# A change to a kernel

A Trainium2 kernel in raw Bass. Each change is traced through the code before it is run; then its result is given, and at the end why.

## The inputs

From the reference program:

~~~python
D_MODEL = 1024
BATCH = 1
SEQ = 256
DEPTH = 2
HGRN_HEADS = 4
HGRN_HEAD_DIM = 128
HGRN_WIDTH = HGRN_HEADS * HGRN_HEAD_DIM
HGRN_CHUNK = 64
SB_HEADS = 8
SB_HEAD_DIM = 64
SB_WIDTH = SB_HEADS * SB_HEAD_DIM
SB_BLOCK = 128
FFN_DIM = 3584
N_EXPERTS = 8
TOP_K = 2
RMS_EPS = 1e-6
IN_WIDTH = 4 * HGRN_WIDTH + 3 * SB_WIDTH + 2 * D_MODEL
GRID_W = 64
CTX_LEN = 256
HEAD_DIM = 64
MIX_WIDTH = D_MODEL
GROUP_WIDTH = MIX_WIDTH // 2
N_Q_HEADS = GROUP_WIDTH // HEAD_DIM
N_KV_HEADS = N_Q_HEADS // 4
KV_WIDTH = N_KV_HEADS * HEAD_DIM
HYENA_WIDTH = GROUP_WIDTH
HYENA_ORDER = 2
HYENA_SHORT_CONV = 3
HYENA_EMB = 33
HYENA_HIDDEN = 64
HYENA_DECAY_TARGET = 1e-2
HYENA_SHORT_DECAY_PCT = 0.3
HYENA_LONG_DECAY_PCT = 1.5
Q_BLOCK = 128
WINDOW = 128
NA_ROWS = 8
NA_COLS = 16
ROPE_THETA = 10000.0
EPS = 1e-6
NEG_INF = -1e30
N_EVEN = (DEPTH + 1) // 2
N_ODD = DEPTH // 2
EVEN_SPLITS = (GROUP_WIDTH, KV_WIDTH, KV_WIDTH, (HYENA_ORDER + 1) * HYENA_WIDTH, GROUP_WIDTH, HYENA_WIDTH)
def setup_inputs(seed=0):
    out = dict(first_inputs(seed))
    for name, value in second_inputs(seed + 1).items():
        if name != "x":
            out[name + "_2"] = value
    return out
def setup_inputs(seed=0):
    import zlib
    import numpy as np
    out = dict(_drawn_inputs(seed))
    spreads = {}
    factors = {'hgrn_lb_logits': 2.962,
     'hgrn_out_norm': 2.982,
     'glob_q_norm_2': 8.0,
     'glob_k_norm_2': 8.0,
     'hy_conv_b_2': 2.693,
     'win_q_norm_2': 8.0,
     'win_k_norm_2': 8.0,
     'win_sink_2': 8.0,
     'nat_q_norm_2': 8.0,
     'nat_k_norm_2': 8.0,
     'nat_rpb_2': 38.292}
    for name, (base, spread) in spreads.items():
        noise = np.random.default_rng([zlib.crc32(name.encode()), seed]).standard_normal(out[name].shape)
        drawn = base * np.exp(spread * noise) if base else spread * noise
        out[name] = jnp.asarray(drawn.astype(out[name].dtype))
    for name, factor in factors.items():
        out[name] = (out[name] * factor).astype(out[name].dtype)
    return out
~~~

## The kernel

This version passes the check below. Parts that the changes do not touch are left out, as marked.

~~~python
from contextlib import ExitStack
import numpy as np
import concourse.bass as bass
from concourse import mybir
F32 = mybir.dt.float32
F32R = mybir.dt.float32r
BF16 = mybir.dt.bfloat16
I32 = mybir.dt.int32
ACT = mybir.ActivationFunctionType
ALU = mybir.AluOpType
AX = mybir.AxisListType
P = 128
D = 1024
KD = D // P
S = 256
# ... lines 16 to 45 left out
K_EPS = K_LOW + 64
# ... lines 47 to 98 left out
def two_blocks(nc, panels, x_in, ctx_in, consts_in, small_in, dft_in, decay_in, pos_in, w1_in, w2_in, w3_in,
               skip_in, rpb_in, out):
    stack = ExitStack()
    with stack:
# ... lines 103 to 105 left out
        def sem(name):
            if name not in sems:
                sems[name] = stack.enter_context(nc.semaphore(name))
            return sems[name]
# ... lines 110 to 122 left out
        proj = sb("proj", 26 * 512)
# ... lines 124 to 170 left out
        def squares(j):
# ... lines 172 to 181 left out
        STEPS = E * FSTEP
        def first_of(s):
            return 3 * s - 1 if s else 0
        def wide_low(p, a, b):
            s = p % RING
            return ring_low[:, s * PW + a:s * PW + b]
        h3 = hT[:, :].rearrange("p (k n) -> p k n", k=KD)
        y3 = yT[:, :].rearrange("p (k n) -> p k n", k=KD)
        x3 = xT[:, :].rearrange("p (k n) -> p k n", k=KD)
        c3 = cT[:, :].rearrange("p (k n) -> p k n", k=KD)
        ones1 = cst[:, K_ONE:K_ONE + 1]
        eps1 = cst[:, K_EPS:K_EPS + 1]
        def ada(layer, a, b):
            return ada_both[:, 48 * layer + a:48 * layer + b]
        def final_squares(j):
            return hT[:, j * 512:(j + 1) * 512]
        def ada_rows(j):
# ... lines 199 to 204 stand in the diff
        O_high = (over("O_high_0", at_proj, (C_HU + 8) * 512, PW), over("O_high_1", at_proj, C_HU * 512, PW))
        def y_high(k):
            return Y_high[:, k * 512:(k + 1) * 512]
        def K(at, n=P):
            return cst[:, at:at + n]
        def bank(b, n=1):
            return ps[:, b:b + n, :].rearrange("p b n -> p (b n)")
        def slot(p, a, b):
            s = p % RING
            return ring[:, s * PW + a:s * PW + b]
        def qk_chunks(layer):
            if layer == 0:
                return [(C_Q + c, 512, 0, True) for c in range(4)] + [(C_K, 512, 1, True)]
            return ([(C_Q + c, S, 2, True) for c in range(4)] + [(C_K, 512, 3, True)]
                    + [(C_NQ + c, S, 4, False) for c in range(4)] + [(C_NK + c, 512, 5, False) for c in range(4)])
        def padded(c, half):
            if half == 0:
# ... lines 222 to 224 left out
        def attention_units(layer):
# ... lines 226 to 246 left out
                    v=lambda n: proj[:, (C_NV + 2 * (h // 4)) * 512 + n * S + (h % 4 // 2) * P:][:, 0:P],
                    mask=arena[:, (h * 2 + qt) * S:(h * 2 + qt + 1) * S].rearrange("p (r c) -> p r c", r=4)[:, :, ::-1],
                    gate=proj[r, (C_HG + c) * 512 + qt * P:][:, 0:P],
                    y=yT[r, (4 + c) * 512 + qt * P:][:, 0:P]))
            if layer == 0:
                for c in range(4):
                    for half in range(2):
                        for stream in range(2):
                            for qt in range(2):
                                gqa(c, half, qt, stream, "plain")
            else:
                for c in range(4):
                    for half in range(2):
                        for qt in range(2):
                            gqa(c, half, qt, 0, "window")
                for h in range(8):
                    for qt in range(2):
                        neighbour(h, qt)
# ... lines 265 to 271 stand in the diff
        def qk_root(i):
            return arena[:, 9216:9728] if i % 2 else rstd[:, :]
        def probs(layer, i):
            return arena[:, (6144 if layer else 0) + (i % 3) * 520:][:, 0:520]
        def probsT(layer, i):
            return arena[:, (7704 if layer else 4096) + (i % 2) * 512:][:, 0:512]
        def scores_sb(i):
            return hT[:, (i % 2) * 520:(i % 2) * 520 + 520]
        hN = yT[:, 0:2048]
        SEL = arena[:, 4096:6144]
        slot_weight = rt[:, 384:392]
        crowded = stack.enter_context(nc.sbuf_tensor("crowded", [1, 1], I32))
        block = stack.enter_context(nc.Block())
        LANDED = [sem(f"panel_landed_{s}") for s in range(RING)]
        DONE = sem("panels_multiplied")
        def split(t, p, a, b):
            s = p % SPLIT
            return t[:, s * PW + a:s * PW + b]
# ... lines 290 to 318 left out
        def _(pe):
# ... lines 320 to 342 left out
            def mean_square(j, b):
                pe.wait_ge(sem("pair_squared"), nth(pe, "pair_squared"))
                for c in range(2):
                    last = mm(bank(b)[:, 0:S], K(K_1024), squares(j)[:, c * S:(c + 1) * S],
# ... lines 347 to 737 left out
                def step(ex, f, i=0):
                    s = ex * FSTEP + f
                    if f == 0:
                        pe.wait_ge(sem("tokens_split"), ex + 1)
                    if f == FSTEP - 1 and ex < E - 1:
                        gather(ex + 1)
                    if ex == 0 and f == 1:
                        pe.wait_ge(sem("slot_weights_copied"), 2)
                    up(ex, s, 0, i)
                    if s:
                        turn(s - 1, i)
                    if f == 2 and ex:
                        scatter(ex - 1, (2, 3))
                    up(ex, s, 4, i)
                    if f == 1 and ex:
                        pe.wait_ge(sem("rows_split"), ex)
                        scatter(ex - 1, (0, 1))
                    if f == 1:
                        zero(4)
                        zero(5)
                    if s:
                        down(s - 1, i)
# ... lines 760 to 790 left out
            def hyena_filters():
# ... lines 792 to 799 left out
                def energy(o):
                    pe.wait_ge(sem("taps_squared"), nth(pe, "taps_squared"))
                    if o:
                        pe.wait_ge(sem("taps_root_ready"), 1)
# ... lines 804 to 806 left out
                def spectrum(o):
                    pe.wait_ge(sem("taps_combined"), nth(pe, "taps_combined"))
                    if o:
                        pe.wait_ge(sem("filter_spectrum_ready"), 1)
                    for m in range(2):
                        for cs in range(2):
                            for tb in range(2):
                                last = mm(bank(4 + 2 * m + cs),
                                          arena[:, 4096 + cs * 512 + tb * S + m * P:][:, 0:P],
                                          proj[:, COMBINED[o] + cs * 1024 + tb * 512:][:, 0:512], tb == 0, tb == 1)
                    last.then_inc(sem("spectrum_sum"), 1)
# ... lines 818 to 826 left out
                pe.wait_ge(sem("filter_hidden_ready"), nth(pe, "filter_hidden_ready"))
                mm(bank(3)[0:64, 0:S], proj[0:64, 2880:2944], h1, True, True).then_inc(sem("filter_hidden_sum"), 1)
                pe.wait_ge(sem("context_squared"), 1)
                for k in range(KD):
                    last = mm(bank(1)[:, 0:S], K(K_1024), hT[:, 2048 + k * S:2048 + (k + 1) * S], k == 0, k == KD - 1)
                pe.wait_ge(sem("filter_hidden_ready"), nth(pe, "filter_hidden_ready"))
                pe.wait_ge(sem("filter_tables_landed"), 16 * 4)
                taps(0)
                for j in range(4):
                    pe.wait_ge(sem("pair_squared"), nth(pe, "pair_squared"))
                    for c in range(2):
                        last = mm(bank(2)[:, 0:S], K(K_1024), final_squares(j)[:, c * S:(c + 1) * S],
                                  j == 0 and c == 0, j == 3 and c == 1)
                last.then_inc(sem("mean_square_ready"), 1)
                pe.wait_ge(sem("taps_ready"), nth(pe, "taps_ready"))
                taps(1)
                energy(0)
# ... lines 844 to 851 stand in the diff
                    return y_parts[:, k, a:b], h_parts[:, k, a:b]
                def swap(i):
                    pe.wait_ge(sem("qk_normed"), qk_done[0] + i + 1)
                    if i >= 2:
                        pe.wait_ge(sem("qk_swap_taken"), 5 * layer + i - 1)
                    c = chunks[i][0]
                    mm(bank(6 + i % 2)[:, 0:S], K(K_SWAP), proj[:, c * 512:c * 512 + S], True, True) \
                        .then_inc(sem("qk_swapped"), 1)
                def mean_square(i):
                    n = chunks[i][1]
                    if i >= 2:
                        pe.wait_ge(sem("qk_root_ready"), qk_done[0] + i - 1)
                    pe.wait_ge(sem("qk_squared"), nth(pe, "qk_squared"))
                    mm(bank(4 + i % 2)[:, 0:n], K(K_BD), qk_square(i)[:, 0:n], True, True) \
                        .then_inc(sem("qk_mean_square"), 1)
                for p in range(IN2):
                    q = at[0]
                    at[0] += 1
                    if layer == 0 and p < 2:
                        if p == 0:
                            pe.wait_ge(sem("wide_panel_split"), nth(pe, "wide_panel_split", 2))
                        else:
                            pe.wait_ge(sem("taps_root_ready"), 2)
                    else:
                        pe.wait_ge(sem("wide_panel_split"), nth(pe, "wide_panel_split"))
                    W2 = lambda a, b: (N_high[p % 2][:, a:b], wide_low(q, a, b))
                    b = 2 * (p % 2)
                    if p >= 2:
                        pe.wait_ge(sem("pair_copied"), nth(pe, "pair_copied"))
                    wide = layer == 0 or p in (2, 5, 6)
                    n = 512 if wide else S
                    if p == 0:
                        for k in range(KD):
                            pe.wait_ge(sem("h_mod_split"), nth(pe, "h_mod_split", 2 - layer))
                            for m in range(2):
                                last = mm3(bank(b + m)[:, 0:n], W2(k * 256 + m * P, k * 256 + (m + 1) * P),
# ... lines 888 to 893 stand in the diff
                        for tb in range(4):
                            for k in range(KD):
                                last = mm3(bank(b, 2)[:, tb * S:(tb + 1) * S], X(k, tb * P, (tb + 1) * P),
                                           W2(k * 256, (k + 1) * 256), k == 0, k == KD - 1)
                    elif p == 2:
                        for k in range(KD):
                            mm3(bank(b), W2(k * 256, k * 256 + P), X(k, 0, 512), k == 0, k == KD - 1)
                        for tb in range(4):
                            for k in range(KD):
                                last = mm3(bank(b + 1)[:, tb * P:(tb + 1) * P], X(k, tb * P, (tb + 1) * P),
                                           W2(k * 256 + P, (k + 1) * 256), k == 0, k == KD - 1)
                    else:
                        for m in range(2):
                            for k in range(KD):
                                last = mm3(bank(b + m)[:, 0:n], W2(k * 256 + m * P, k * 256 + (m + 1) * P),
                                           X(k, 0, n), k == 0, k == KD - 1)
                    last.then_inc(DONE, 1)
# ... lines 911 to 917 stand in the diff
                            mean_square(i)
                qk_done[0] += len(chunks)
                pe.wait_ge(sem("pair_copied"), nth(pe, "pair_copied", 2))
                pe.wait_ge(sem("qk_done"), nth(pe, "qk_done"))
            def hyena():
                nat = yT[:, :]
                for j in range(8):
                    part, tb = j // 4, j % 4
                    if j == 0:
                        pe.wait_ge(sem("short_conv_done"), nth(pe, "short_conv_done"))
                    if j >= 2:
                        pe.wait_ge(sem("natural_copied"), nth(pe, "natural_copied"))
                    for c in range(4):
                        last = nc.tensor.transpose(bank(j % 2)[:, c * P:(c + 1) * P],
                                                   proj[:, (C_HU + part * 4 + c) * 512 + tb * P:][:, 0:P], K(K_ID))
                    last.then_inc(sem("natural_ready"), 1)
                pe.wait_ge(sem("natural_copied"), nth(pe, "natural_copied", 2))
                def spectrum(s):
                    z = nat[:, s * 1024:(s + 1) * 1024]
                    for m in range(2):
                        for cs in range(2):
                            for tb in range(2):
                                last = mm(bank(4 * s + 2 * m + cs),
                                          arena[:, 4096 + cs * 512 + tb * S + m * P:][:, 0:P],
                                          z[:, tb * 512:(tb + 1) * 512], tb == 0, tb == 1)
                        last.then_inc(sem("z_spectrum_ready"), 1)
                def inverse(o, s):
                    pe.wait_ge(sem("y_spectrum_ready"), nth(pe, "y_spectrum_ready"))
                    Y = hT[:, s * 2048:(s + 1) * 2048]
                    if o == 0:
                        for tb in range(2):
                            for j in range(4):
                                kc, cs = j // 2, j % 2
                                last = mm(bank(4 * s + tb), arena[:, 5120 + cs * 512 + kc * S + tb * P:][:, 0:P],
                                          Y[:, j * 512:(j + 1) * 512], j == 0, j == 3)
                    else:
                        for c in range(4):
                            for j in range(4):
                                kc, cs = j // 2, j % 2
                                last = mm(bank(4 * s + c // 2)[:, (c % 2) * S:(c % 2 + 1) * S],
                                          Y[:, j * 512 + c * P:j * 512 + (c + 1) * P],
                                          arena[:, 5120 + cs * 512 + kc * S:][:, 0:S], j == 0, j == 3)
                    last.then_inc(sem("hyena_inverse_ready"), 1)
                spectrum(0)
                spectrum(1)
                inverse(0, 0)
                inverse(0, 1)
                for s in range(2):
                    pe.wait_ge(sem("hyena_z_ready"), nth(pe, "hyena_z_ready"))
                    spectrum(s)
# ... lines 968 to 1018 left out
            def out2(layer):
# ... lines 1020 to 1028 left out
                        last.then_inc(DONE, 1)
                        continue
                    q = at[0]
                    at[0] += 1
                    if j:
                        pe.wait_ge(sem("out_panel_split"), j)
                    for i, m in ([(i, m) for i in range(KD) for m in range(2)] if j == 0 else
                                 [(i, m) for m in range(2) for i in range(KD)]):
                        if j == 0 and m == 0:
                            pe.wait_ge(sem("out_chunk_split"), i + 1)
                        k = Y_FIRST[i]
                        a, b = k * 256 + m * P, k * 256 + (m + 1) * P
                        last = mm3(bank(2 * j + m), (O_high[j % 2][:, a:b], wide_low(q, a, b)),
                                   (y_high(k), y_parts[:, k, :]), i == 0, i == KD - 1)
                    last.then_inc(DONE, 1)
                    if j:
                        mean_square_both(j - 1)
                if layer == 0:
# ... lines 1047 to 1055 stand in the diff
                out2(layer)
        @block.scalar
        def _(act):
            chain = [0]
            def step(ins):
                chain[0] += 1
                ins.then_inc(sem("scalar_steps"), 1)
                act.wait_ge(sem("scalar_steps"), chain[0])
            def f(o, i, fn, **kw):
                return nc.scalar.activation(o, i, fn, **kw)
            panel = [0]
            def multiplied(k):
                panel[0] += k
                act.wait_ge(DONE, panel[0])
            def square_pair(j, first=False):
                if first:
                    act.wait_ge(sem("inputs_landed"), 48)
                else:
                    act.wait_ge(sem("x_part"), nth(act, "x_part"))
                f(squares(j).rearrange("p (k n) -> p k n", k=2), x3[:, 2 * j:2 * j + 2, :], ACT.Square) \
# ... lines 1076 to 1081 left out
            def norm_root(n, b=0):
                act.wait_ge(sem("mean_square_ready"), nth(act, "mean_square_ready"))
                f(rstd[:, 0:n], bank(b)[:, 0:n], ACT.Sqrt, bias=eps1).then_inc(sem("root_ready"), 1)
# ... lines 1085 to 1178 left out
            def hgrn(layer):
# ... lines 1180 to 1183 left out
                def forget_log():
                    act.wait_ge(sem("forget_abs_ready"), nth(act, "forget_abs_ready"))
                    step(f(e0, e0, ACT.Exp))
                    if layer == 1:
                        step(f(lbs[:, 4:8], lbs[:, 4:8], ACT.Exp))
                        step(f(lbs[:, 4:8], lbs[:, 4:8], ACT.Ln, bias=ones1))
                    f(e0, e0, ACT.Ln, bias=ones1).then_inc(sem("forget_log_ready"), 1)
# ... lines 1191 to 1193 left out
                def bounded_log():
# ... lines 1195 to 1198 left out
                    f(e1, e1, ACT.Ln, bias=ones1).then_inc(sem("forget_log_ready"), 1)
# ... lines 1200 to 1207 left out
                def hgrn_root():
                    act.wait_ge(sem("hgrn_mean_square_ready"), nth(act, "hgrn_mean_square_ready"))
                    f(E[1], bank(2, 2), ACT.Sqrt, bias=eps1).then_inc(sem("hgrn_root_ready"), 1)
                return forget_log, hgrn_key, bounded_log, level, hgrn_square, hgrn_root
            def stick():
# ... lines 1213 to 1216 left out
                def stick_log(g):
# ... lines 1218 to 1221 left out
                    f(L, L, ACT.Ln, bias=ones1).then_inc(sem("stick_log_ready"), 1)
# ... lines 1223 to 1288 left out
                def step(ex, fs, i=0):
                    s = ex * FSTEP + fs
                    p = first_of(s + 1)
                    if fs == 1 and ex:
                        rows(ex - 1)
                    high(p, i)
                    if fs == FSTEP - 1 and ex < E - 1:
                        tokens_high(ex + 1)
                    if s:
                        hidden_high(s - 1, i)
                    if s < STEPS - 1:
                        high(p + 1, i)
                    act.wait_ge(DONE, i * 6 + (p0 + first_of(s) + 2))
                    f(sg[s % 2], bank(s % 2)[:, 0:S], ACT.Silu).then_inc(sem("moe_gate"), 1)
                    if s < STEPS - 1:
                        high(p + 2, i)
# ... lines 1305 to 1321 left out
            for layer in range(2):
# ... lines 1323 to 1341 left out
                else:
# ... lines 1343 to 1345 left out
                    for tb in range(2):
                        ins = f(rt[:, 16 + 8 * tb:24 + 8 * tb], rt[:, 8 * tb:8 * tb + 8], ACT.Exp,
                                bias=rt[:, 34 + tb:35 + tb])
# ... lines 1349 to 1368 left out
            def modulated_high(layer):
                for k, s in ([(k, s) for k in range(KD) for s in range(2)] if layer == 0 else
                             [(k, s) for s in range(2) for k in range(KD)]):
                    act.wait_ge(sem("h_scaled"), nth(act, "h_scaled"))
                    f(y_parts[:, k, s * S:(s + 1) * S], h3[:, k, s * S:(s + 1) * S], ACT.Identity,
                      bias=ada(layer, 2 * k + s, 2 * k + s + 1)).then_inc(sem("h_mod_high"), 1)
            def hyena_filters():
                def hidden(n):
                    act.wait_ge(sem("filter_phase_ready"), nth(act, "filter_phase_ready"))
                    f(proj[0:64, 2304 + 256 * n:2560 + 256 * n], proj[0:64, 2944:3200], ACT.Sin) \
                        .then_inc(sem("filter_hidden_ready"), 1)
                def final_square(j):
                    act.wait_ge(sem("x_part"), nth(act, "x_part"))
                    f(final_squares(j).rearrange("p (k n) -> p k n", k=2), x3[:, 2 * j:2 * j + 2, :], ACT.Square) \
                        .then_inc(sem("pair_squared"), 1)
                def taps_square(o):
                    act.wait_ge(sem("taps_ready"), nth(act, "taps_ready"))
                    if o:
                        act.wait_ge(sem("taps_energy_ready"), 1)
# ... lines 1388 to 1396 stand in the diff
                narrow_part(panel[0], 0)
                hidden(0)
                act.wait_ge(sem("context_landed"), 16)
                f(hT[:, 2048:4096], cT[:, :], ACT.Square).then_inc(sem("context_squared"), 1)
                norm_root(S)
                hidden(1)
                for j in range(4):
                    final_square(j)
                taps_square(0)
                act.wait_ge(sem("mean_square_ready"), nth(act, "mean_square_ready"))
                f(rstd[:, 0:S], bank(2)[:, 0:S], ACT.Sqrt, bias=eps1)
                f(rstd[:, S:512], bank(1)[:, 0:S], ACT.Sqrt, bias=eps1).then_inc(sem("root_ready"), 1)
                taps_root(0)
                taps_square(1)
                modulated_high(0)
                taps_root(1)
            def narrow_part(p0, p):
# ... lines 1414 to 1419 left out
            def project2(layer):
                p0 = panel[0]
                chunks = qk_chunks(layer)
                squares, _ = qk_turns(layer)
                def square(i):
                    c, n = chunks[i][0:2]
                    f(qk_square(i)[:, 0:n], proj[:, c * 512:c * 512 + n], ACT.Square).then_inc(sem("qk_squared"), 1)
                def root(i):
                    if i >= 2:
                        act.wait_ge(sem("qk_normed"), qk_done[0] + i - 1)
                    act.wait_ge(sem("qk_mean_square"), nth(act, "qk_mean_square"))
                    n = chunks[i][1]
                    f(qk_root(i)[:, 0:n], bank(4 + i % 2)[:, 0:n], ACT.Sqrt, bias=eps1).then_inc(sem("qk_root_ready"), 1)
                for p in range(IN2):
                    multiplied(1)
                    if p + 2 < IN2:
                        narrow_part(p0, p + 2)
                    b = 2 * (p % 2)
                    wide = layer == 0 or p in (2, 5, 6, 7, 8)
                    o = proj[:, 2 * p * 512:(2 * p + 2) * 512]
                    i = bank(b, 2)
                    if not wide:
                        o = o.rearrange("q (a n) -> q a n", a=2)[:, :, 0:S]
                        i = i.rearrange("q (a n) -> q a n", a=2)[:, :, 0:S]
                    f(o, i, ACT.Silu if p >= 9 else ACT.Copy).then_inc(sem("pair_copied"), 1)
                    for c in range(len(chunks)):
                        if squares[c] == p:
# ... lines 1447 to 1452 stand in the diff
                qk_done[0] += len(chunks)
            def hyena():
                nat = yT[:, :]
                for j in range(8):
                    act.wait_ge(sem("natural_ready"), nth(act, "natural_ready"))
                    f(nat[:, j * 512:(j + 1) * 512], bank(j % 2), ACT.Copy).then_inc(sem("natural_copied"), 1)
                act.wait_ge(sem("qk_done"), 1)
                for half in range(2):
                    k = proj[half * 64:half * 64 + 64, C_K * 512:(C_K + 1) * 512]
                    f(K_STACK[half][0:64], k, ACT.Copy)
                    f(K_STACK[half][64:128], k, ACT.Copy).then_inc(sem("qk_parts_high"), 1)
                for c in range(4):
                    for half in range(2):
                        f(Q_STACK[2 * c + half][0:64], proj[half * 64:half * 64 + 64, (C_Q + c) * 512:(C_Q + c + 1) * 512],
                          ACT.Copy).then_inc(sem("qk_parts_high"), 1)
            def out_split_high():
                def panel_high(j):
# ... lines 1470 to 1491 left out
            def attend(layer):
# ... lines 1493 to 1501 left out
                for i in range(n + 2):
                    if i < n:
# ... lines 1504 to 1507 left out
                        if u["kind"] != "plain":
# ... lines 1509 to 1517 left out
                            f(pr[:, 0:w], scores_sb(i)[:, 0:w], ACT.Exp, bias=nm, accum_out=acc) \
                                .then_inc(sem("probs_scaled_exp"), 1)
                        else:
                            nth(act, "scores_ready")
                            act.wait_ge(sem("max_ready"), nth(act, "max_ready"))
                            f(pr[:, 0:u["keys"]], bank(b + i % 2)[:, 0:u["keys"]], ACT.Exp, bias=nm, scale=0.125,
# ... lines 1524 to 1532 left out
            hyena_filters()
            for layer in range(2):
# ... lines 1535 to 1537 left out
                project2(layer)
# ... lines 1539 to 1583 left out
        def _(dve):
            chain = [0]
            def step(ins):
                chain[0] += 1
                ins.then_inc(sem("vector_steps"), 1)
                dve.wait_ge(sem("vector_steps"), chain[0])
# ... lines 1590 to 1602 left out
            def root():
                dve.wait_ge(sem("root_ready"), nth(dve, "root_ready"))
                step(V.reciprocal(rstd[:, 0:S], rstd[:, 0:S]))
# ... lines 1606 to 1689 left out
            def hgrn(layer):
# ... lines 1691 to 1753 left out
                def hgrn_normed():
                    dve.wait_ge(sem("hgrn_root_ready"), nth(dve, "hgrn_root_ready"))
                    step(V.reciprocal(lf, lf))
# ... lines 1757 to 1902 left out
            step(V.reciprocal(rt[:, 38:40], rt[:, 36:38]))
# ... lines 1904 to 1958 left out
                def step(ex, f, i=0):
                    s = ex * FSTEP + f
                    p = first_of(s + 1)
                    if f == 1 and ex:
                        split_rows(ex - 1)
                    low(p, i)
                    if f == FSTEP - 1 and ex < E - 1:
                        tokens_low(ex + 1)
                    if s:
                        hidden_low(s - 1, i)
                    if f == 2 and ex:
                        add_rows(ex - 1, (2, 3))
                    if s < STEPS - 1:
                        low(p + 1, i)
                    if f == 1 and ex:
                        add_rows(ex - 1, (0, 1))
                    dve.wait_ge(sem("moe_gate"), i * 2 + (s + 1))
                    V.tensor_tensor(hb[s % 2], sg[s % 2], bank(s % 2)[:, 256:512], ALU.mult) \
                        .then_inc(sem("moe_hidden"), 1)
                    if s < STEPS - 1:
                        low(p + 2, i)
# ... lines 1980 to 2034 left out
            def hyena_filters():
# ... lines 2036 to 2039 left out
                    if n:
                        dve.wait_ge(sem("filter_hidden_ready"), 1)
                    step(V.tensor_scalar(arg, bank(3)[0:64, 0:S], sml[0:64, S_HYP + n:S_HYP + n + 1],
                                         sml[0:64, S_HYP + 2:S_HYP + 3], ALU.add, ALU.mult))
                    step(V.tensor_scalar(turn, arg, 1.0 / (2 * PI), None, ALU.mult))
                    step(V.tensor_scalar(turn, turn, 12582912.0, None, ALU.add))
                    step(V.tensor_scalar(turn, turn, 12582912.0, None, ALU.subtract))
                    for part in (6.28125, 0.0019350051879882812, 3.019916050561733e-07):
                        step(V.scalar_tensor_tensor(arg, turn, -part, arg, ALU.mult, ALU.add))
                    signal(V.tensor_scalar(arg, arg, 3.1415925, -3.1415925, ALU.min, ALU.max), "filter_phase_ready")
                def taps(o):
                    dve.wait_ge(sem("filter_taps_sum"), nth(dve, "filter_taps_sum"))
                    dve.wait_ge(sem("filter_tables_landed"), 16 * 4)
                    for tb in range(2):
                        d = proj[:, 8192 + tb * 512:8192 + (tb + 1) * 512].unsqueeze(1).to_broadcast([P, 2, 512])
                        step(V.tensor_tensor(TAPS[o][:, tb * 1024:(tb + 1) * 1024].rearrange("p (d n) -> p d n", d=2),
                                             ps[:, 4 + 2 * tb:6 + 2 * tb, :], d, ALU.mult))
# ... lines 2057 to 2063 stand in the diff
                        dve.wait_ge(sem("taps_combined"), 2)
# ... lines 2065 to 2071 stand in the diff
                narrow_part(panel[0], 1)
                hidden(0)
                narrow_part(panel[0], 0)
                hidden(1)
                root()
                for k in range(KD):
                    ins = V.scalar_tensor_tensor(x3[:, k, :], x3[:, k, :], sml[:, S_FIN + k:S_FIN + k + 1],
                                                 rstd[:, 0:S], ALU.mult, ALU.mult)
                    if k % 2:
                        signal(ins, "x_part")
                taps(0)
                taps(1)
                dve.wait_ge(sem("root_ready"), nth(dve, "root_ready"))
# ... lines 2085 to 2097 stand in the diff
                                            ada(layer, 16, 32).rearrange("p (c s) -> p c s", s=2), 1.0, g,
                                            ALU.add, ALU.mult))
            def scale(layer):
                dve.wait_ge(sem("context_landed"), 16)
                for k in range(KD):
                    for s, src in enumerate((x3, c3)):
                        V.scalar_tensor_tensor(h3[:, k, s * S:(s + 1) * S], src[:, k, :],
                                               ada_a[:, 2 * k + s:2 * k + s + 1], rstd[:, s * S:(s + 1) * S],
                                               ALU.mult, ALU.mult).then_inc(sem("h_scaled"), 1)
            def modulated_low(layer, k, s):
                dve.wait_ge(sem("h_mod_high"), nth(dve, "h_mod_high"))
                a = slice(s * S, (s + 1) * S)
# ... lines 2110 to 2116 stand in the diff
                    for s, src in enumerate((x3, c3)):
                        r = rstd[:, s * S:(s + 1) * S]
                        step(V.reciprocal(r, r))
                        for k in range(KD):
                            V.scalar_tensor_tensor(h3[:, k, s * S:(s + 1) * S], src[:, k, :],
                                                   ada_a[:, 2 * k + s:2 * k + s + 1], r,
                                                   ALU.mult, ALU.mult).then_inc(sem("h_scaled"), 1)
                            if k:
                                modulated_low(1, k - 1, s)
                        modulated_low(1, KD - 1, s)
                chunks = qk_chunks(layer)
                squares, swaps = qk_turns(layer)
# ... lines 2129 to 2134 stand in the diff
                    for i in range(len(chunks)):
                        if squares[i] == p:
                            qk_norm(chunks, i)
                    if layer == 0 and 5 <= p < 11:
                        dve.wait_ge(sem("pair_copied"), p - 1)
                        short_conv(2 * (p - 5))
                        short_conv(2 * (p - 5) + 1)
                announce("qk_done")
                dve.wait_ge(sem("pair_copied"), IN2 * (layer + 1))
                if layer == 0:
                    announce("short_conv_done")
            def short_conv(j):
                hu = proj[:, (C_HU + j) * 512:(C_HU + j + 1) * 512]
                t = arena[:, 8192 + (j % 2) * 512:8704 + (j % 2) * 512]
                src, dst = (a.rearrange("p (s t) -> p s t", s=2) for a in (hu, t))
                w = lambda n: sml[:, S_CW + 3 * j + n:S_CW + 3 * j + n + 1]
                step(V.tensor_scalar(dst, src, w(1), sml[:, S_CB + j:S_CB + j + 1], ALU.mult, ALU.add))
# ... lines 2152 to 2161 left out
            def qk_norm(chunks, i):
# ... lines 2163 to 2166 left out
                step(V.reciprocal(r, r))
# ... lines 2168 to 2177 left out
            def hyena():
                dve.wait_ge(sem("natural_copied"), nth(dve, "natural_copied", 8))
                nat = yT[:, :]
                for o in range(2):
                    for s in range(2):
                        Y = hT[:, s * 2048:(s + 1) * 2048]
                        for m in range(2):
                            dve.wait_ge(sem("z_spectrum_ready"), nth(dve, "z_spectrum_ready"))
                            T = lambda cs: arena[:, ((o * 2 + m) * 2 + cs) * 512:][:, 0:512]
# ... lines 2187 to 2231 left out
            def attend(layer):
# ... lines 2233 to 2240 left out
                for i in range(n + 4):
# ... lines 2242 to 2261 left out
                    if 1 <= i <= n:
# ... lines 2263 to 2266 left out
                        step(V.reciprocal(rs, stat[:, 8 + j % 4:9 + j % 4]))
# ... lines 2268 to 2279 left out
            def out2(layer):
# ... lines 2281 to 2290 left out
                        V.tensor_tensor(wide_low(p0, k * 256, (k + 1) * 256), slot(p0, k * 256, (k + 1) * 256),
                                        O_high[0][:, k * 256:(k + 1) * 256].bitcast(F32), ALU.subtract) \
                            .then_inc(sem("out_chunk_split"), 1)
                    panel_low(1)
                    condition(1)
                    narrow_part(p0 + OUTP, 0)
                    narrow_part(p0 + OUTP, 1)
                for j in range(OUTP):
                    if layer == 0 and j in (1, 2):
                        panel_low(j + 1)
                    multiplied(1)
                    for m in range(2):
                        for s, dst in enumerate((x3, c3)[:2 - layer]):
                            c = 2 * j + m
                            step(V.scalar_tensor_tensor(
                                dst[:, c, :], bank(c)[:, s * S:(s + 1) * S],
                                ada(layer, 32 + 2 * c + s, 33 + 2 * c + s), dst[:, c, :], ALU.mult, ALU.add))
                    if layer == 0:
# ... lines 2309 to 2317 stand in the diff
                attend(layer)
                out2(layer)
def _columns(w):
    n = w.shape[1] // 256
    return w.reshape(KD, P, n, 256).transpose(2, 1, 0, 3).reshape(n, P, PW)
def _branch(w):
    return w.reshape(4, P, 2, 512).transpose(2, 1, 0, 3).reshape(2, P, PW)
def _rows(w):
    return w.reshape(FSTEP, 2, P, D).transpose(0, 2, 1, 3).reshape(FSTEP, P, PW)
def _chunks(v):
    return v.reshape(-1, P).T
def kernel(**inputs):
    import concourse.bacc as _bacc
    from concourse.bass_utils import run_bass_kernel_spmd as _run
    a = {k: np.asarray(v) for k, v in inputs.items()}
    panels = np.empty((PANELS, P, PW), np.float32)
    at = 0
# ... lines 2335 to 2358 left out
    for layer in range(2):
# ... lines 2360 to 2373 left out
    for layer in range(2):
# ... lines 2375 to 2414 left out
~~~

## The check

Each version is built for the chip and then run in the instruction-level simulator with its race detector on. The run must end, and the outputs must be finite and agree with the reference within bounds. A version can fail by a data race, a semaphore race, a deadlock, NaN or inf, wrong values, a read of memory that it has not written, or a refusal by the build. The simulator fills memory that was never written with NaN and refuses most reads of bytes that still belong to an earlier tile. The race detector takes semaphore waits and drains, with what follows from them, as order. Queue order serves between TensorE's matmuls and transposes, except in the row-tile case below; on another engine it does not order a compute instruction's write after an earlier compute instruction's read, whatever the distance. It also counts as data races, when nothing orders them, two engines on one PSUM bank and 32-partition quadrant, reads included; two matmuls from different row tiles of one tiling mode into one bank and quadrant; and two Pool instructions in which different Q7 cores both read or both write the same 16 partitions, the cores being counted from each operand's start partition. A wait on an engine's compute instruction covers its earlier compute instructions. Most reads of SBUF or PSUM bytes last written under another tensor's name are refused, padding included.

## Change 1, to the kernel above

~~~diff
--- before.py
+++ after.py
@@ -199,6 +199,8 @@
             return arena[0:4, 8704 + (j % 2) * 512:9216 + (j % 2) * 512]
         TAPS = (proj[:, 4096:6144], arena[:, 2048:4096])
         COMBINED = (6144, 4096)
+        def rnorm(o):
+            return proj[:, 2304:2816] if o else proj[:, 3456:3968]
         cond_k = cond_parts[:, :].rearrange("p (k a s) -> p k a s", a=2, s=2)
         Y_FIRST = (4, 5, 6, 7, 0, 1, 2, 3)
         Y_high = over("Y_high", at_arena, 0, KD * 512)
@@ -265,7 +267,7 @@
             return us
         ATTEND_BANKS = ((2, 6, 0), (0, 2, 4))
         def qk_turns(layer):
-            squares = [1, 1, 2, 2, 3] if layer == 0 else [1, 2, 2, 3, 3, 4, 5, 5, 6, 6, 7, 7, 8]
+            squares = [2, 2, 3, 3, 4] if layer == 0 else [2, 3, 3, 4, 4, 5, 6, 6, 7, 7, 8, 8, 9]
             return squares, [p + 2 for p in squares]
         def qk_square(i):
             return arena[:, 8192 + (i % 2) * 512:8704 + (i % 2) * 512]
@@ -844,8 +846,8 @@
                 pe.wait_ge(sem("taps_ready"), nth(pe, "taps_ready"))
                 spectrum(0)
                 energy(1)
-                spectrum(1)
-            def project2(layer):
+                return spectrum
+            def project2(layer, filter_spectrum=None):
                 chunks = qk_chunks(layer)
                 squares, swaps = qk_turns(layer)
                 def X(k, a, b):
@@ -888,6 +890,8 @@
                                            X(k, 0, n), k == 0, k == KD - 1)
                         last.then_inc(DONE, 1)
                         continue
+                    if layer == 0 and p == 2:
+                        filter_spectrum(1)
                     if layer == 1 and p == 2:
                         pe.wait_ge(sem("h_mod_split"), nth(pe, "h_mod_split", KD))
                     if layer == 1 and p in (7, 8):
@@ -911,7 +915,7 @@
                     for i in range(len(chunks)):
                         if swaps[i] == p and chunks[i][3]:
                             swap(i)
-                    if layer == 0 and p == 1:
+                    if layer == 0 and p == 2:
                         pe.wait_ge(sem("filter_spectrum_ready"), 2)
                     for i in range(len(chunks)):
                         if squares[i] == p:
@@ -1047,9 +1051,9 @@
                     mean_square_both(3)
             pv_count = [0]
             qk_done = [0]
-            hyena_filters()
+            filter_spectrum = hyena_filters()
             for layer in range(2):
-                project2(layer)
+                project2(layer, filter_spectrum)
                 if layer == 0:
                     hyena()
                 attend(layer)
@@ -1388,9 +1392,7 @@
                     f(proj[:, 9216:11264], TAPS[o], ACT.Square).then_inc(sem("taps_squared"), 1)
                 def taps_root(o):
                     act.wait_ge(sem("taps_energy_ready"), o + 1)
-                    if o:
-                        act.wait_ge(sem("filter_spectrum_ready"), 1)
-                    f(proj[:, 3456:3968], bank(3), ACT.Sqrt, bias=eps1).then_inc(sem("taps_root_ready"), 1)
+                    f(rnorm(o), bank(3), ACT.Sqrt, bias=eps1).then_inc(sem("taps_root_ready"), 1)
                 narrow_part(panel[0], 1)
                 for j in range(4):
                     final_square(j)
@@ -1447,6 +1449,8 @@
                             root(c)
                     if any(squares[c] == p + 1 for c in range(len(chunks))):
                         act.wait_ge(sem("pair_copied"), IN2 * layer + p + 1)
+                        if layer == 0 and p == 1:
+                            act.wait_ge(sem("filter_spectrum_ready"), 1)
                     for c in range(len(chunks)):
                         if squares[c] == p + 1:
                             square(c)
@@ -2057,7 +2061,7 @@
                     signal(V.memset(TAPS[o][0:1, 512:1024], 0.0), "taps_ready")
                 def taps_rnorm(o):
                     dve.wait_ge(sem("taps_root_ready"), nth(dve, "taps_root_ready"))
-                    step(V.reciprocal(proj[:, 3456:3968], proj[:, 3456:3968]))
+                    step(V.reciprocal(rnorm(o), rnorm(o)))
                 def spectrum(o):
                     dve.wait_ge(sem("spectrum_sum"), nth(dve, "spectrum_sum"))
                     if o:
@@ -2065,7 +2069,7 @@
                     for m in range(2):
                         for cs in range(2):
                             t = arena[:, ((o * 2 + m) * 2 + cs) * 512:][:, 0:512]
-                            step(V.tensor_tensor(t, bank(4 + 2 * m + cs), proj[:, 3456:3968], ALU.mult))
+                            step(V.tensor_tensor(t, bank(4 + 2 * m + cs), rnorm(o), ALU.mult))
                             if cs == 0:
                                 step(V.tensor_tensor(t, t, arena[:, 8704 + o * 512:8704 + (o + 1) * 512], ALU.add))
                     announce("filter_spectrum_ready")
@@ -2085,13 +2089,13 @@
                 step(V.reciprocal(rstd[:, :], rstd[:, :]))
                 condition(0)
                 scale(0)
-                taps_rnorm(0)
-                spectrum(0)
                 for k in range(KD):
                     for s in range(2):
                         modulated_low(0, k, s)
+                taps_rnorm(0)
+                spectrum(0)
                 taps_rnorm(1)
-                spectrum(1)
+                return spectrum
             def condition(layer):
                 g = sml[:, S_NG + layer * KD:S_NG + (layer + 1) * KD].unsqueeze(2).to_broadcast([P, KD, 2])
                 step(V.scalar_tensor_tensor(ada_a[:, :].rearrange("p (c s) -> p c s", s=2),
@@ -2110,7 +2114,7 @@
                 V.scalar_tensor_tensor(h_parts[:, k, a], h3[:, k, a], ada(layer, 2 * k + s, 2 * k + s + 1),
                                        y_parts[:, k, a].bitcast(F32), ALU.add, ALU.subtract) \
                     .then_inc(sem("h_mod_split"), 1)
-            def project2(layer):
+            def project2(layer, filter_spectrum=None):
                 p0 = panel[0]
                 if layer:
                     dve.wait_ge(sem("root_ready"), nth(dve, "root_ready"))
@@ -2129,6 +2133,8 @@
                 for p in range(IN2):
                     if p + 2 < IN2:
                         narrow_part(p0, p + 2)
+                    if layer == 0 and p == 1:
+                        filter_spectrum(1)
                     for i in range(len(chunks)):
                         if swaps[i] == p and chunks[i][3]:
                             rope(chunks, i)
@@ -2309,9 +2315,9 @@
                         announce("both_part")
                 if layer:
                     announce("x_done")
-            hyena_filters()
+            filter_spectrum = hyena_filters()
             for layer in range(2):
-                project2(layer)
+                project2(layer, filter_spectrum)
                 panel[0] += IN2
                 if layer == 0:
                     hyena()
~~~

### Trace

1. Hunks in order.
 - New `rnorm(o)`: o=0 is `proj[:, 3456:3968]`, o=1 is `proj[:, 2304:2816]`.
 - `qk_turns`: every square turn moves one panel later, and so does every swap turn (square + 2).
 - PE `hyena_filters` returns `spectrum` instead of issuing `spectrum(1)`; `project2` takes it as a parameter.
 - PE calls `filter_spectrum(1)` at layer 0, p=2, before that panel's matmuls.
 - PE wait `filter_spectrum_ready` >= 2 moves from p=1 to p=2, after the DONE increment.
 - PE passes the closure into `project2`.
 - ACT `taps_root` writes `rnorm(o)` and loses its `filter_spectrum_ready` >= 1 wait.
 - ACT `project2` gains `filter_spectrum_ready` >= 1 at p=1, before the squares.
 - DVE `taps_rnorm` and `spectrum` use `rnorm(o)`; the low splits precede spectrum 0; `spectrum(1)` moves to p=1, after `narrow_part(p0, 3)`.
 - DVE receives its closure the same way.

2. The removed ACT wait. `taps_root(1)` used to overwrite the normaliser that DVE `spectrum(0)` reads. Does the new target still collide with it? 2304:2816 is disjoint from 3456:3968. Its earlier contents on rows 0:64 are the two hidden activations: `proj[0:64, 2304 + 256 * n:...]` covers 2304:2560 and 2560:2816. PE finishes `taps(1)` before `energy(1)`, and ACT waits `taps_energy_ready` >= 2 before the Sqrt, so PE's reads are finished. The Sqrt fills all 128 rows of `rnorm(1)` before DVE's reciprocal, which waits `taps_root_ready` at its second value. That suspicion closes.

3. Does the new order deadlock? DVE low splits need `h_mod_high`; ACT reaches `modulated_high(0)` after `taps_square(1)`, which waits `taps_ready` and `taps_energy_ready` >= 1. Neither depends on a filter spectrum. DVE then runs spectrum 0. PE's `spectrum(0)` precedes `energy(1)`, so `spectrum_sum` reaches 1. ACT's second root needs energy 2 only. At DVE p=1, `spectrum(1)` needs `spectrum_sum` 2, which PE raises at p=2. PE gets there with wide splits 0, 1 and 2, `taps_root_ready` 2 and the first `pair_copied`. DVE issued split 2 at its p=0. No cycle.

4. PSUM. PE p=0 uses banks 0,1; p=1 uses banks 2,3. Bank 3 was read by `taps_root(1)`, and p=1 waits `taps_root_ready` >= 2. PE `spectrum(1)` writes banks 4 to 7 after waiting `filter_spectrum_ready` >= 1, so DVE spectrum 0 has finished reading them. The first QK `mean_square` writes bank 4 at p=2 after the >= 2 wait. The banks are ordered.

5. Arena. ACT at p=1 issues squares 0 and 1, since both turns equal 2. They write 8192:8704 and 8704:9216. DVE spectrum 0 reads 8704:9216, and the added ACT wait >= 1 closes that. DVE spectrum 1 reads 9216:9728. `qk_root(1)` writes that range only after `qk_mean_square`, which PE issues after the >= 2 wait. That closes too. The last layer-0 square turn is 4; `qk_norm` at DVE p=4 precedes `short_conv` at p=5, so 8192:9216 is free by then.

6. Now the projection copies against the live filter buffers in `proj`. ACT writes `o = proj[:, 2 * p * 512:(2 * p + 2) * 512]`:
 - p=0: 0:1024; p=1: 1024:2048.
 - p=2: 2048:3072, which contains all of `rnorm(1)`, 2304:2816.
 - p=3: 3072:4096, containing `rnorm(0)`.
 - p=4 and p=5: 4096:6144, which is `COMBINED[1]`, read by PE `spectrum(1)` before its p=2 matmuls, hence closed by DONE.
 - last, p=12: 12288:13312, away from these buffers.

7. `rnorm(0)` under the p=3 copy: PE waits `filter_spectrum_ready` >= 1 before `spectrum(1)`, and later DONE increments carry that order to ACT. It closes.

8. `rnorm(1)` under the p=2 copy: what orders DVE's last read before ACT's write? The read is `step(V.tensor_tensor(t, bank(4 + 2 * m + cs), rnorm(o), ALU.mult))`, four times (m,cs = 00, 01, 10, 11), and completion is announced as `filter_spectrum_ready` = 2. ACT at p=2 runs `multiplied(1)`, then `narrow_part(p0, 4)`, then the copy. So DONE for panel 2 must carry the order, if anything does.

9. What PE requires before that DONE. Its wide-split count is 2 at p=0, unchanged at p=1, and 3 at p=2. DVE splits panels 1 and 0 in `hyena_filters`, panel 2 at its p=0, panel 3 at its p=1, and only then calls `filter_spectrum(1)`. Count 3 therefore lies before spectrum 1. `pair_copied` >= 1 is an ACT event. PE's own `spectrum(1)` waits `filter_spectrum_ready` >= 1, not 2. After it come the p=2 matmuls into banks 0,1 and `last.then_inc(DONE, 1)`. The wait >= 2 comes later still, too late to guard this DONE.

10. ACT's own waits: at p=1 it waits >= 1 only. Root 0 and the `qk_mean_square` wait at p=2 come after the copy. The body of ACT `narrow_part` is left out. DVE's next split, panel 4, follows spectrum 1 and belongs to DVE p=2; no printed line makes ACT wait for it before its own part of panel 4. The Trainium skill's overview says engines run in parallel and synchronise only through semaphores, so a long group of PE matmuls gives no order with DVE.

11. The consequence by hand: PE raises `spectrum_sum` = 2 and goes straight on to panel 2. DVE starts multiplying bank 4 by 2304:2816. DONE rises, and ACT copies bank 0 over 2048:2560 and bank 1 over 2560:3072. The overlap is 512 columns on all 128 partitions, a read and a write with no path between them. Timing may often let DVE finish first, but a detector working from waits still sees the pair as unordered. Before the change, the >= 2 wait at PE p=1 stood ahead of panel 2 and would have covered this address.

12. Weighing. Deadlock, banks, arena and initialisation close. The open pair is DVE's read of `rnorm(1)` against ACT's panel 2 copy, and it is unordered on every schedule. Wrong filter values would arise only if the copy actually overtook the reads, so they rank below. The expected first failure is a data race in `proj[:, 2304:2816]`. The remaining doubt is an unseen wait inside ACT's `narrow_part`.

Verdict before the run: it fails with a data race (chance of passing: 6 in 100).

### Result

The version failed with a data race.

~~~text
RaceCondition: Single-core race (core 0)
WRITE(proj) without proper synchronization with prior op READ(proj) which is DVE instruction #1070, but this WRITE is only synchronized with DVE instructions through #1063.
Prior Instruction I-16819 : DVE TensorTensor wait:S[vector_steps]>=105 out=[dt.float32@arena_set+3584:[[9728, 128], [1, 512]]] in=[dt.float32@ps_set+3584:[[4096, 128], [1, 512]], dt.float32@proj_set+2304:[[13312, 128], [1, 512]]] op=AluOpType.mult  update:S[vector_steps]++1
Current Instruction I-14065 : ACT Activation out=[dt.float32@proj_set+2048:[[13312, 128], [1, 1024]]] in=[dt.float32@ps_set:[[4096, 128], [1, 1024]], 0, 1, 0] func=ActivationFunctionType.Copy  update:S[pair_copied]++1
~~~

## Trying a fix

Steps 8 to 11 found this fault. DVE #1070 reads `proj` from 2304, which is `rnorm(1)`; ACT's panel 2 copy writes 1024 columns from 2048 with DVE known only through #1063. The copy must wait for `filter_spectrum_ready` to reach 2.

~~~diff
--- before.py
+++ after.py
@@ -1439,4 +1439,6 @@
                     b = 2 * (p % 2)
                     wide = layer == 0 or p in (2, 5, 6, 7, 8)
+                    if layer == 0 and p == 2:
+                        act.wait_ge(sem("filter_spectrum_ready"), 2)
                     o = proj[:, 2 * p * 512:(2 * p + 2) * 512]
                     i = bank(b, 2)
~~~

The second announcement follows all four DVE reads, so the wait orders them before the copy. No cycle is visible: `spectrum(1)` needs PE's second `spectrum_sum`, raised before panel 2's matmuls, and DVE's split of panel 3, whose ACT half was issued at p=1. PE keeps its own wait for banks 4 to 7. What remains is a second race hidden by the first, most likely in left-out `rope` or `narrow_part` lines now that the turns are later. Chance of passing: 85 in 100.

The patched version passed the check.

The run confirms that the wait for 2 before ACT's p=2 copy orders it after the DVE reads, and that this check finds no second fault behind it; the patched version was not run on a chip. The patch cures the fault and leaves `spectrum(1)` where the change put it, but that copy and what follows it on ACT no longer overlap DVE's `spectrum(1)`. PE could instead wait for 2 after its own `spectrum(1)` and before panel 2's DONE; a wait ahead of its `spectrum(1)` would deadlock, since DVE needs the second `spectrum_sum`. The forecast's hidden race in left-out lines was a guess and did not appear.

## Why change 1 failed

The deciding rule comes from the run's message and the Trainium skill's overview: engines synchronise only through semaphores. In the starting kernel `spectrum(1)` preceded DVE's `project2`, PE's wait for 2 at p=1 stood before panel 2, and the normaliser lay at 3456:3968, which the panel copies first overwrite at p=3. A chip is exposed too: a copy that overtook DVE would replace the normaliser with projection values. Whether timing lets that happen was not run.

The trace in hindsight. The trace's forecast was right. Steps 8 to 10 decided it, and they hold. Steps 10 and 12 left open a wait inside ACT's unprinted `narrow_part`; the message settles that none covered the last multiply. Step 2's claim that PE runs `taps(1)` before `energy(1)` rests on the printed order of the calls; the body of PE's `taps` is left out, and that of `energy` in part. The patched version, which adds only the ACT wait, also bears out the closures on deadlock, banks and arena under this check.

To carry over. When a computation is moved later into a loop that recycles its scratch columns, find the iteration whose write covers them, and check that a wait for the last read stands before that write or before the increment that releases it. A wait for an earlier count does not by itself cover it, nor does one that the releasing engine makes only after that increment; a wait on the writing engine, ahead of the write, does.
